# A change to a kernel

A Trainium2 kernel in Tile for eight cores. Each change is traced through the code before it is run; then its result is given, and at the end why.

## The inputs

From the reference program:

~~~python
D_MODEL = 1024
BATCH = 1
SEQ = 1024
DEPTH = 1
CHUNK = 64
Q_BLOCK = 128
PLE_DIM = 256
GLA_HEADS = 4
GLA_DK = D_MODEL // 8
GLA_DV = D_MODEL // 4
GLA_LOWRANK = 16
GLA_TAU = 16.0
SB_HEADS = 8
SB_DH = D_MODEL // 8
GLA_QK = GLA_HEADS * GLA_DK
GLA_V = GLA_HEADS * GLA_DV
SB_W = SB_HEADS * SB_DH
EPS = 1e-6
kernel_name = "hybrid_gla_stickbreak_gated_block"
_drawn_inputs = setup_float32
def setup_float32(seed: int = 0) -> dict:
    key = jax.random.key(0)
    ks = jax.random.split(key, 16)
    d_in = _d_in()
    f32 = jnp.float32
    def nrm(k, shape, fan_in):
        return jax.random.normal(k, shape, f32) * (fan_in ** -0.5)
    def gain(k, shape):
        return 1.0 + 0.05 * jax.random.normal(k, shape, f32)
    return {
        "x": jax.random.normal(ks[0], (BATCH, SEQ, D_MODEL), f32),
        "p": jax.random.normal(ks[1], (DEPTH, BATCH, SEQ, PLE_DIM), f32),
        "g_mix": gain(ks[2], (DEPTH, D_MODEL)),
        "w_in": nrm(ks[3], (DEPTH, D_MODEL, d_in), D_MODEL),
        "w_alpha": nrm(ks[4], (DEPTH, GLA_LOWRANK, GLA_QK), GLA_LOWRANK),
        "b_alpha": 0.5 + 0.1 * jax.random.normal(ks[5], (DEPTH, GLA_QK), f32),
        "g_gla_out": gain(ks[6], (DEPTH, GLA_HEADS, GLA_DV)),
        "w_out_gla": nrm(ks[7], (DEPTH, GLA_V, D_MODEL), GLA_V),
        "w_out_sb": nrm(ks[8], (DEPTH, SB_W, D_MODEL), SB_W),
        "w_out": nrm(ks[9], (DEPTH, D_MODEL, D_MODEL), D_MODEL),
        "g_ple": gain(ks[10], (DEPTH, D_MODEL)),
        "w_ple_gate": nrm(ks[11], (DEPTH, D_MODEL, D_MODEL), D_MODEL),
        "w_ple": nrm(ks[12], (DEPTH, PLE_DIM, D_MODEL), PLE_DIM),
        "g_final": gain(ks[13], (D_MODEL,)),
    }
def setup_float32(seed=0):
    import zlib
    import numpy as np
    out = dict(_drawn_inputs(seed))
    spreads = {}
    factors = {'b_alpha': 4.586, 'g_gla_out': 3.976, 'g_ple': 20.903}
    for name, (base, spread) in spreads.items():
        noise = np.random.default_rng([zlib.crc32(name.encode()), seed]).standard_normal(out[name].shape)
        drawn = base * np.exp(spread * noise) if base else spread * noise
        out[name] = __import__('jax').numpy.asarray(drawn.astype(out[name].dtype))
    for name, factor in factors.items():
        out[name] = (out[name] * factor).astype(out[name].dtype)
    return out
def setup_inputs():
    return {k: jnp.asarray(v).astype(jnp.bfloat16) for k, v in setup_float32(0).items()}
~~~

## The kernel

This version passes the check below.

~~~python
import numpy as np
import concourse.bass as bass
import concourse.tile as tile
from concourse import libnrt, mybir
from concourse.masks import make_identity
from concourse.kernels.custom_comms.mesh import (
    tile_mesh_allgather_device,
    tile_mesh_alltoall_device,
)
BF = mybir.dt.bfloat16
F16 = mybir.dt.float16
F32 = mybir.dt.float32
ACTF = mybir.ActivationFunctionType
ALU = mybir.AluOpType
GROUPS = [list(range(8))]
EPS = 1e-6
OFF_QA, OFF_KA, OFF_VA, OFF_LR, OFF_GA = 0, 512, 1024, 2048, 2064
OFF_QB, OFF_KB, OFF_VB, OFF_GB, OFF_M = 3088, 4112, 5136, 6160, 7184
def input_shard_spec():
    pair = ("core_a", "core_b")
    return {
        "w_alpha": (None, None, pair),
        "b_alpha": (None, pair),
        "g_gla_out": (None, pair, None),
    }
def kernel(tc, ins, outs):
    nc = tc.nc
    out = outs[0]
    x_d = ins["x"][0]
    p_d = ins["p"][0, 0]
    w_in = ins["w_in"][0].rearrange("(k p) c -> p k c", p=128)
    pid = nc.sync.partition_id()
    half = pid % 2
    head = pid // 2
    vpid = nc.vector.partition_id()
    from contextlib import ExitStack
    with ExitStack() as st:
        cp = st.enter_context(tc.sbuf_pool(name="const", bufs=1))
        wp = st.enter_context(tc.sbuf_pool(name="wts", bufs=1))
        big = st.enter_context(tc.sbuf_pool(name="big", bufs=1))
        KB = 1024
        RX, RM, RH, RW, RT = 0, 16 * KB, 48 * KB, 64 * KB, 86 * KB
        RB = 94 * KB
        sp = st.enter_context(tc.sbuf_pool(name="sp", bufs=1))
        sb = st.enter_context(tc.sbuf_pool(name="sb", bufs=3))
        pacc = st.enter_context(tc.psum_pool(name="pacc", bufs=3))
        pz = st.enter_context(tc.psum_pool(name="pz", bufs=4))
        po = st.enter_context(tc.psum_pool(name="po", bufs=1))
        xt = []
        def xload(i):
            t = big.tile([128, 1024], BF, name=f"xt{i}", offset=RX + i * 2 * KB)
            nc.sync.dma_start(out=t[:], in_=x_d[i * 128:(i + 1) * 128, :])
            xt.append(t)
        wnext = [RW]
        def wload(off, n, name):
            t = big.tile([128, 8, n], BF, name=name, offset=wnext[0])
            wnext[0] += 16 * n
            nc.sync.dma_start(out=t[:], in_=w_in[:, :, bass.ds(off, n)])
            return t
        hT = big.tile([128, 8, 1024], BF, name="hT", offset=RH)
        pm = cp.tile([8, 128], BF, name="pm")
        prow = cp.tile([11, 128], BF, name="prow")
        xload(0)
        nc.sync.dma_start(out=pm[:], in_=ins["g_mix"][0].rearrange("(k p) -> k p", p=128))
        xload(1)
        xload(2)
        xload(3)
        wgb = wload(OFF_GB + pid * 128, 128, "wgb")
        wkb = wload(OFF_KB + pid * 128, 128, "wkb")
        wqb = wload(OFF_QB + pid * 128, 128, "wqb")
        nc.sync.dma_start_transpose(hT[:, :, 512:1024], x_d[512:1024, :])
        xload(4)
        xload(5)
        xload(6)
        xload(7)
        wga = wload(OFF_GA + head * 256, 256, "wga")
        nc.sync.dma_start(out=prow[0:8, :], in_=ins["g_ple"][0].rearrange("(k p) -> k p", p=128))
        nc.sync.dma_start(out=prow[8:9, :], in_=ins["b_alpha"][:, :])
        nc.sync.dma_start(out=prow[9:11, :], in_=ins["g_gla_out"][0, 0].rearrange("(b p) -> b p", p=128))
        wvb = wload(OFF_VB + pid * 128, 128, "wvb")
        wva = big.tile([128, 8, 272], BF, name="wva", offset=wnext[0])
        wnext[0] += 8 * 272 * 2
        nc.sync.dma_start(out=wva[:, :, 0:256], in_=w_in[:, :, bass.ds(OFF_VA + head * 256, 256)])
        nc.sync.dma_start(out=wva[:, :, 256:272], in_=w_in[:, :, OFF_LR:OFF_LR + 16])
        wal = wp.tile([16, 128], BF, name="wal")
        nc.sync.dma_start(out=wal[:], in_=ins["w_alpha"][0])
        wka = wload(OFF_KA + head * 128, 128, "wka")
        wqa = wload(OFF_QA + head * 128, 128, "wqa")
        x_own = sp.tile([128, 1024], BF, name="x_own")
        p_own = sp.tile([128, 256], BF, name="p_own")
        for a in range(2):
            nc.sync.dma_start(out=x_own[a * 64:(a + 1) * 64, :], in_=x_d[bass.ds(pid * 64 + a * 512, 64), :])
            nc.sync.dma_start(out=p_own[a * 64:(a + 1) * 64, :], in_=p_d[bass.ds(pid * 64 + a * 512, 64), :])
        flag_t = nc.inline_tensor(np.tile(np.array([[0.0], [1.0]], np.float32), (4, 128)).reshape(8, 128), name="flagtab")
        flag = cp.tile([128, 1], F32, name="flag")
        nc.sync.dma_start(out=flag[:], in_=flag_t[bass.ds(pid, 1), :].rearrange("o p -> p o"))
        wm = big.tile([128, 8, 2048], BF, name="wm", offset=RM)
        nc.sync.dma_start(out=wm[:], in_=w_in[:, :, OFF_M:OFF_M + 2048])
        def wfull(key, name, k=8, off=None, later=None):
            t = wp.tile([128, k, 1024], BF, name=name) if off is None else big.tile([128, k, 1024], BF, name=name, offset=off)
            i = nc.sync.dma_start(out=t[:], in_=ins[key][0].rearrange("(k p) c -> p k c", p=128))
            if later is not None:
                tc.add_manual_dep(i.ins, later.ins.name, mybir.DependencyInfo(mybir.DependencyClass.Sync, mybir.DependencyReason.DATA),
                                  reason="exchange before weights")
            return t
        wpl = wfull("w_ple", "wpl", 2)
        wos = wfull("w_out_sb", "wos")
        gfin = cp.tile([128, 1024], BF, name="gfin")
        nc.sync.dma_start(out=gfin[:], in_=ins["g_final"][:].unsqueeze(0).to_broadcast([128, 1024]))
        ident = cp.tile([128, 128], BF, name="ident")
        make_identity(nc, ident[:])
        ones = cp.tile([128, 128], BF, name="ones")
        nc.gpsimd.memset(ones[:], 1.0)
        mhalf = cp.tile([128, 1], F32, name="mhalf")
        nc.gpsimd.memset(mhalf[:], -0.5)
        nc.scalar.preload_act_table_set("silu_and_others")
        def rows_to_cols(rows, n, name):
            pt = pz.tile([128, 8, 128], BF, name="pt", tag="z")
            nc.tensor.transpose(pt[:, 0, 0:(n + 1) // 2 * 2][:, 0:n], rows[:], ident[0:n, 0:n])
            c = cp.tile([128, n], F32, name=name)
            nc.vector.tensor_copy(out=c[:], in_=pt[:, 0, 0:n])
            return c
        NOSYNC = mybir.DependencyInfo(mybir.DependencyClass.NoSync, mybir.DependencyReason.DATA)
        def after(inst, *prev):
            for q in prev:
                tc.add_manual_dep(inst.ins, q.ins.name, NOSYNC, reason="activation table order")
            return inst
        silu_insts, sp_insts, exp_insts, pre = [], [], [], []
        def act_sp(**kw):
            sp_insts.append(after(nc.scalar.activation(func=ACTF.Softplus, **kw), pre[0]))
        def act_el(**kw):
            i = after(nc.scalar.activation(**kw), pre[1])
            exp_insts.append(i)
            return i
        hTo = sp.tile([128, 8, 128], BF, name="hTo")
        ssx = cp.tile([128, 8], F32, name="ssx")
        rsn = cp.tile([128, 8], F32, name="rsn")
        rsB = sp.tile([128, 1024], F32, name="rsB")
        def tr_tile(i):
            pt = pz.tile([128, 8, 128], BF, name="pt", tag="z")
            for k in range(8):
                nc.tensor.transpose(pt[:, k, :], xt[i][:, k * 128:(k + 1) * 128], ident[:])
            return pt
        def gain_hT(hf):
            for k in range(8):
                h = hT[:, k, hf * 512:(hf + 1) * 512]
                nc.vector.tensor_scalar(out=h, in0=h, scalar1=gm[:, k:k + 1], scalar2=None, op0=ALU.mult)
        def sumsq_tile(i):
            junk = sb.tile([128, 1024], BF, name="junk", bufs=1)
            nc.scalar.activation(out=junk[:], in_=xt[i][:], func=ACTF.Square, accum_out=ssx[:, i:i + 1])
        def rs_diag(hf):
            sl = slice(hf * 4, hf * 4 + 4)
            nc.gpsimd.tensor_scalar(out=rsn[:, sl], in0=ssx[:, sl], scalar1=1.0 / 1024, scalar2=EPS, op0=ALU.mult, op1=ALU.add)
            nc.gpsimd.tensor_tensor(out=rsn[:, sl], in0=rsn[:, sl], in1=mhalf[:].to_broadcast([128, 4]), op=ALU.pow)
            rhi = cp.tile([128, 4], BF, name=f"rhi{hf}")
            nc.gpsimd.tensor_copy(out=rhi[:], in_=rsn[:, sl])
            rlo = cp.tile([128, 4], BF, name=f"rlo{hf}")
            nc.gpsimd.tensor_tensor(out=rlo[:], in0=rsn[:, sl], in1=rhi[:], op=ALU.subtract)
            dg = sb.tile([128, 2, 4, 128], BF, name="dg", tag="dgh", bufs=1)
            for part, r, eng in ((0, rhi, nc.vector), (1, rlo, nc.gpsimd)):
                eng.tensor_tensor(out=dg[:, part], in0=ident[:].unsqueeze(1).to_broadcast([128, 4, 128]),
                                  in1=r[:].unsqueeze(2).to_broadcast([128, 4, 128]), op=ALU.mult)
            return dg
        def rs_row(hf, dg, scalar):
            ps = po.tile([128, 512], F32, name="oT")
            for part in range(2):
                nc.tensor.matmul(ps[:], lhsT=ones[:], rhs=dg[:, part].rearrange("p a b -> p (a b)"), start=(part == 0), stop=(part == 1))
            if scalar:
                nc.scalar.copy(out=rsB[:, hf * 512:(hf + 1) * 512], in_=ps[:])
            else:
                nc.vector.tensor_copy(out=rsB[:, hf * 512:(hf + 1) * 512], in_=ps[:])
        def projT(w, col, m, src, lo, n=512, z=False):
            ps = pz.tile([128, 512], F32, name="z", tag="z") if z else pacc.tile([128, 512], F32, name="acc")
            for k in range(8):
                nc.tensor.matmul(ps[:m, :n], lhsT=w[:, k, col:col + m], rhs=src[:, k, lo:lo + n],
                                 start=(k == 0), stop=(k == 7))
            return ps
        xoff = [RX]
        def xtmp(name):
            t = big.tile([128, 512], F32, name=name, offset=xoff[0])
            xoff[0] += 2 * KB
            return t
        def silu_from(ps, rsb, name):
            g = xtmp(name + "_g")
            nc.vector.tensor_tensor(out=g[:], in0=ps, in1=rsb, op=ALU.mult)
            r = sp.tile([128, 512], BF, name=name)
            silu_insts.append(nc.scalar.activation(out=r[:], in_=g[:], func=ACTF.Silu))
            return r
        scale = 128.0 ** -0.5
        sgb, sga = [], []
        qTb = sp.tile([128, 1024], BF, name="qTb")
        kTb = sp.tile([128, 1024], BF, name="kTb")
        def sb_gate(hf, ps):
            sgb.append(silu_from(ps[:], rsB[:, hf * 512:(hf + 1) * 512], f"sgb{hf}"))
        def sb_k(hf, ps):
            sl = slice(hf * 512, (hf + 1) * 512)
            nc.vector.tensor_tensor(out=kTb[:, sl], in0=ps[:], in1=rsB[:, sl], op=ALU.mult)
        def sb_q(hf, ps):
            sl = slice(hf * 512, (hf + 1) * 512)
            nc.vector.scalar_tensor_tensor(out=qTb[:, sl], in0=ps[:], scalar=scale, in1=rsB[:, sl], op0=ALU.mult, op1=ALU.mult)
        ntri = cp.tile([128, 128], F16, name="ntri")
        nc.gpsimd.memset(ntri[:], -1.0)
        nc.gpsimd.affine_select(out=ntri[:], in_=ntri[:], compare_op=ALU.is_ge, fill=0.0, base=0,
                                pattern=[[-1, 128]], channel_multiplier=1)
        nones = cp.tile([128, 128], F16, name="nones")
        nc.gpsimd.memset(nones[:], -1.0)
        m01 = cp.tile([128, 128], F16, name="m01")
        nc.gpsimd.memset(m01[:], 1.0)
        nc.gpsimd.affine_select(out=m01[:], in_=m01[:], compare_op=ALU.is_gt, fill=0.0, base=0,
                                pattern=[[1, 128]], channel_multiplier=-1)
        mneg = cp.tile([128, 128], BF, name="mneg")
        nc.gpsimd.memset(mneg[:], 0.0)
        nc.gpsimd.affine_select(out=mneg[:], in_=mneg[:], compare_op=ALU.is_gt, fill=-1e30, base=0,
                                pattern=[[1, 128]], channel_multiplier=-1)
        mpast = cp.tile([128, 4, 128], mybir.dt.int8, name="mpast")
        mfut = cp.tile([128, 4, 128], mybir.dt.int8, name="mfut")
        tm = sb.tile([128, 4, 128], BF, name="tm", tag="q2", bufs=2)
        nc.gpsimd.memset(tm[:], 1.0)
        nc.gpsimd.affine_select(out=tm[:], in_=tm[:], compare_op=ALU.is_ge, fill=0.0, base=0,
                                pattern=[[0, 4], [1, 128]], channel_multiplier=-1)
        nc.gpsimd.memset(tm[0:64, :, 64:128], 0.0)
        nc.gpsimd.tensor_copy(out=mpast[:], in_=tm[:])
        tm2 = sb.tile([128, 4, 128], BF, name="tm2", tag="q2", bufs=2)
        nc.gpsimd.memset(tm2[:], 1.0)
        nc.gpsimd.affine_select(out=tm2[:], in_=tm2[:], compare_op=ALU.is_gt, fill=0.0, base=0,
                                pattern=[[0, 4], [-1, 128]], channel_multiplier=1)
        nc.gpsimd.memset(tm2[64:128, :, 0:64], 0.0)
        nc.gpsimd.tensor_copy(out=mfut[:], in_=tm2[:])
        rmask = cp.tile([128, 8, 64], BF, name="rmask")
        nc.gpsimd.memset(rmask[:], 1.0)
        nc.gpsimd.memset(rmask[:, :, 0:1], 0.0)
        epsb = cp.tile([128, 1], F32, name="epsb")
        nc.gpsimd.memset(epsb[:], EPS)
        warm = big.tile([128, 512], BF, name="warm", offset=RB)
        nc.vector.memset(warm[:], 0.0)
        def warm_up(n):
            ps = po.tile([128, 512], F32, name="oT")
            for _ in range(n):
                nc.tensor.matmul(ps[:], lhsT=warm[:, 0:128], rhs=warm[:], start=True, stop=True)
        hTh = big.tile([128, 8, 512], BF, name="hTh", offset=RT)
        rsBh = sp.tile([128, 512], F32, name="rsBh")
        rsnh = cp.tile([128, 4], F32, name="rsnh")
        st_all = sp.tile([128, 8, 256], BF, name="st_all")
        rso = cp.tile([128, 128], F32, name="rso")
        h2 = lambda n: bass.ds((vpid % 2) * n, n)
        with tc.manual_schedule(engines={mybir.EngineType.PE, mybir.EngineType.Activation, mybir.EngineType.DVE, mybir.EngineType.Pool}):
            warm_up(5)
            gm = rows_to_cols(pm, 8, "gm")
            sumsq_tile(0)
            for i in range(4):
                pt = tr_tile(i)
                nc.vector.tensor_copy(out=hT[:, :, i * 128:(i + 1) * 128], in_=pt[:])
            gain_hT(0)
            sumsq_tile(1)
            sumsq_tile(2)
            sumsq_tile(3)
            warm_up(4)
            ps_g = projT(wgb, 0, 128, hT, 0)
            ps_k = projT(wkb, 0, 128, hT, 0)
            dg = rs_diag(0)
            ps_q = projT(wqb, 0, 128, hT, 0)
            rs_row(0, dg, scalar=True)
            gain_hT(1)
            sb_gate(0, ps_g)
            sb_k(0, ps_k)
            sb_q(0, ps_q)
            sumsq_tile(4)
            sumsq_tile(5)
            sumsq_tile(6)
            sumsq_tile(7)
            ps_g = projT(wgb, 0, 128, hT, 512, z=True)
            ps_k = projT(wkb, 0, 128, hT, 512, z=True)
            nc.vector.tensor_copy(out=hTh[:], in_=hT[:, :, h2(512)])
            nc.vector.tensor_copy(out=hTo[:].rearrange("p k (a t) -> p k a t", a=2),
                                  in_=hT[:].rearrange("p k (a t) -> p k a t", a=2)[:, :, :, bass.ds(vpid * 64, 64)])
            dg = rs_diag(1)
            ps_q = projT(wqb, 0, 128, hT, 512, z=True)
            ps_ga = [projT(wga, 0, 128, hTh, 0, z=True)]
            nc.gpsimd.memset(st_all[:, 0, 0:1], 0.0)
            rs_row(1, dg, scalar=False)
            ps_ga.append(projT(wga, 128, 128, hTh, 0))
            sb_gate(1, ps_g)
            sb_k(1, ps_k)
            nc.vector.tensor_copy(out=rsBh[:], in_=rsB[:, h2(512)])
            nc.vector.tensor_copy(out=rsnh[:], in_=rsn[:, h2(4)])
            sb_q(1, ps_q)
            nc.vector.tensor_copy(out=rso[:].rearrange("p (a t) -> p a t", a=2),
                                  in_=rsB[:].rearrange("p (a t) -> p a t", a=2)[:, :, bass.ds(vpid * 64, 64)])
            for b in range(2):
                sga.append(silu_from(ps_ga[b][:], rsBh[:], f"sga{b}"))
            pcol = rows_to_cols(prow, 11, "pcol")
            gple, bal, gg = pcol[:, 0:8], pcol[:, 8:9], pcol[:, 9:11]
            pre.append(after(nc.scalar.preload_act_table_set("softplus"), *silu_insts))
        vb = sp.tile([128, 8, 128], BF, name="vb")
        def sb_v(b2):
            ps = pacc.tile([128, 512], F32, name="acc")
            for bb in range(4):
                b = b2 * 4 + bb
                for k in range(8):
                    nc.tensor.matmul(ps[:, bb * 128:(bb + 1) * 128], lhsT=hT[:, k, b * 128:(b + 1) * 128],
                                     rhs=wvb[:, k, :], start=(k == 0 and bb == 0), stop=(k == 7), skip_group_check=True)
            nc.vector.tensor_tensor(out=vb[:, b2 * 4:b2 * 4 + 4, :], in0=ps[:].rearrange("p (a b) -> p a b", b=128),
                                    in1=rsn[:, b2 * 4:b2 * 4 + 4].unsqueeze(2).to_broadcast([128, 4, 128]), op=ALU.mult)
        sendB = sp.tile([128, 8, 128], BF, name="sendB")
        sendA = sp.tile([128, 8, 128], BF, name="sendA")
        def block(g, j):
            t0 = max(512 * g, 128 * j)
            return t0, 512 * (g + 1) - t0, t0 - 512 * g, 128 * j >= 512 * g
        def sb_z(g, j):
            t0, n, _, _ = block(g, j)
            z = pz.tile([128, 512], F32, name="z", tag="z")
            nc.tensor.matmul(z[:, :n], lhsT=kTb[:, j * 128:(j + 1) * 128], rhs=qTb[:, t0:t0 + n], start=True, stop=True,
                             skip_group_check=True)
            return z
        Ls = {}
        def sb_logs(g):
            for j in range(4 * g + 3, -1, -1):
                t0, n, o0, diag = block(g, j)
                z = sb_z(g, j)
                L = sp.tile([128, n], F16, name=f"L{g}_{j}")
                act_sp(out=L[:], in_=z[:, :n])
                if diag:
                    nc.vector.tensor_tensor(out=L[:, 0:128], in0=L[:, 0:128], in1=m01[:], op=ALU.mult)
                Ls[g, j] = L
        def sb_attend(g):
            oT = po.tile([128, 512], F32, name="oT")
            jmax = 4 * g + 3
            lacc = None
            for j in range(jmax, -1, -1):
                t0, n, o0, diag = block(g, j)
                z = sb_z(g, j)
                L = Ls[g, j]
                if diag:
                    nc.tensor.matmul(z[:, 0:128], lhsT=ident[:], rhs=mneg[:], start=False, stop=True, skip_group_check=True)
                nc.tensor.matmul(z[:, :n], lhsT=ntri[:], rhs=L[:], start=False, stop=True, skip_group_check=True)
                if lacc is not None:
                    la, c0 = lacc
                    nc.tensor.matmul(z[:, c0 - o0:n], lhsT=nones[:], rhs=la[:, c0:512], start=False, stop=True, skip_group_check=True)
                w = sb.tile([128, 512], BF, name="w", tag="w", bufs=3)
                act_el(out=w[:, :n], in_=z[:, :n], func=ACTF.Exp)
                if j > 0:
                    nla = sb.tile([128, 512], F16, name="lacc", tag="lacc", bufs=3)
                    if lacc is None:
                        nc.vector.tensor_copy(out=nla[:, o0:512], in_=L[:])
                    else:
                        nc.vector.tensor_tensor(out=nla[:, c0:512], in0=la[:, c0:512], in1=L[:, c0 - o0:n], op=ALU.add)
                        if c0 > o0:
                            nc.vector.tensor_copy(out=nla[:, o0:c0], in_=L[:, 0:c0 - o0])
                    lacc = (nla, o0)
                nc.tensor.matmul(oT[:, o0:o0 + n], lhsT=vb[:, j, :], rhs=w[:, :n], start=(j == jmax), stop=(j == 0),
                                 skip_group_check=True)
            nc.vector.tensor_tensor(out=sendB[:, :, g * 64:64 + g * 64], in0=oT[:].rearrange("p (s t) -> p s t", t=64),
                                    in1=sgb[g][:].rearrange("p (s t) -> p s t", t=64), op=ALU.mult)
        sm = big.tile([128, 4, 512], BF, name="sm", offset=RW + 8 * KB)
        def blocksT(ps, js, w, act, fresh):
            for i, j in enumerate(js):
                for k in range(8):
                    nc.tensor.matmul(ps[:, i * 128:(i + 1) * 128], lhsT=w(k, j), rhs=act(k),
                                     start=(fresh and i == 0 and k == 0), stop=(k == 7), skip_group_check=True)
        def m_proj(q, z=False):
            ps = pz.tile([128, 512], F32, name="z", tag="z") if z else pacc.tile([128, 512], F32, name="acc")
            blocksT(ps, range(4), lambda k, j: wm[:, k, (4 * q + j) * 128:(4 * q + j + 1) * 128], lambda k: hTo[:, k, :], True)
            nc.vector.tensor_tensor(out=sm[:, q, :].rearrange("p (j t) -> p j t", j=4), in0=ps[:].rearrange("p (j t) -> p j t", j=4),
                                    in1=rso[:].unsqueeze(1).to_broadcast([128, 4, 128]), op=ALU.mult)
        nbal = cp.tile([128, 1], F32, name="nbal")
        nc.gpsimd.tensor_scalar(out=nbal[:], in0=bal, scalar1=-1.0, scalar2=None, op0=ALU.mult)
        va = sp.tile([128, 4, 256], BF, name="va")
        lrN = cp.tile([128, 4, 16], BF, name="lrN")
        for b in range(4):
            if b == 2:
                sb_logs(0)
            ps = pacc.tile([128, 512], F32, name="acc")
            for k in range(8):
                nc.tensor.matmul(ps[:, 0:272], lhsT=hTh[:, k, b * 128:(b + 1) * 128], rhs=wva[:, k, :], start=(k == 0), stop=(k == 7))
            nc.vector.tensor_scalar(out=lrN[:, b, :], in0=ps[:, 256:272], scalar1=rsnh[:, b:b + 1], scalar2=None, op0=ALU.mult)
            nc.vector.tensor_scalar(out=va[:, b, :], in0=ps[:, 0:256], scalar1=rsnh[:, b:b + 1], scalar2=None, op0=ALU.mult)
        ptl = pz.tile([128, 8, 128], BF, name="pt", tag="z")
        for b in range(4):
            nc.tensor.transpose(ptl[0:16, b, :], lrN[:, b, :], ident[:])
        lrT = big.tile([16, 512], BF, name="lrT", offset=RX + 14 * KB)
        nc.vector.tensor_copy(out=lrT[:], in_=ptl[0:16, 0:4, :].rearrange("p a b -> p (a b)"))
        ups = pacc.tile([128, 512], F32, name="acc")
        nc.tensor.matmul(ups[:], lhsT=wal[:], rhs=lrT[:], start=True, stop=True)
        xoff[0] = RX
        spt = xtmp("spt")
        act_sp(out=spt[:], in_=ups[:], scale=-1.0, bias=nbal[:])
        sb_logs(1)
        kps = projT(wka, 0, 128, hTh, 0)
        kn = big.tile([128, 512], F32, name="kn", offset=RX + 10 * KB)
        nc.vector.tensor_tensor(out=kn[:], in0=kps[:], in1=rsBh[:], op=ALU.mult)
        qps = projT(wqa, 0, 128, hTh, 0)
        qn = big.tile([128, 512], F32, name="qn", offset=RX + 12 * KB)
        nc.vector.scalar_tensor_tensor(out=qn[:], in0=qps[:], scalar=scale, in1=rsBh[:], op0=ALU.mult, op1=ALU.mult)
        pre.append(after(nc.scalar.preload_act_table_set("natural_log_exp_and_others"), *sp_insts))
        cs = big.tile([128, 8, 64], F32, name="cs", offset=RX + 8 * KB)
        cs2 = cs[:].rearrange("p a b -> p (a b)")
        nc.vector.tensor_tensor_scan(out=cs2, data0=rmask[:].rearrange("p a b -> p (a b)"), data1=spt[:],
                                     initial=0.0, op0=ALU.mult, op1=ALU.add)
        eb = sp.tile([128, 8, 64], F32, name="eb")
        enb = sp.tile([128, 8, 64], F32, name="enb")
        eb2 = eb[:].rearrange("p a b -> p (a b)")
        enb2 = enb[:].rearrange("p a b -> p (a b)")
        act_el(out=enb2, in_=cs2, func=ACTF.Exp, scale=1.0 / 16)
        act_el(out=eb2, in_=cs2, func=ACTF.Exp, scale=-1.0 / 16)
        ctot = cp.tile([128, 8], F32, name="ctot")
        nc.vector.tensor_copy(out=ctot[:], in_=cs[:, :, 63])
        cinc = cp.tile([128, 9], F32, name="cinc")
        nc.vector.memset(cinc[:, 0:1], 0.0)
        onesf = cp.tile([128, 8], F32, name="onesf")
        nc.vector.memset(onesf[:], 1.0)
        nc.vector.tensor_tensor_scan(out=cinc[:, 1:9], data0=onesf[:], data1=ctot[:], initial=0.0,
                                     op0=ALU.mult, op1=ALU.add)
        dpre = cp.tile([128, 8], F32, name="dpre")
        act_el(out=dpre[:], in_=cinc[:, 0:8], func=ACTF.Exp, scale=-1.0 / 16)
        kd = sp.tile([128, 512], BF, name="kd")
        ki = sp.tile([128, 512], BF, name="ki")
        nc.vector.tensor_tensor(out=kd[:], in0=kn[:], in1=enb2, op=ALU.mult)
        ke = sp.tile([128, 8, 64], BF, name="ke")
        nc.vector.tensor_tensor(out=ke[:], in0=kd[:].rearrange("p (a b) -> p a b", b=64),
                                in1=eb[:, :, 63:64].to_broadcast([128, 8, 64]), op=ALU.mult)
        nc.gpsimd.tensor_tensor(out=ki[:], in0=kn[:], in1=eb2, op=ALU.mult)
        sb_v(0)
        ke2 = ke[:].rearrange("p a b -> p (a b)")
        keT = sp.tile([128, 2, 4, 128], BF, name="keT")
        nc.gpsimd.memset(keT[:], 0.0)
        ptk = pz.tile([128, 8, 128], BF, name="pt", tag="z")
        for b in range(4):
            nc.tensor.transpose(ptk[:, b, :], ke2[:, b * 128:(b + 1) * 128], ident[:])
        for cc in range(2):
            nc.vector.tensor_copy(out=keT[cc * 64:(cc + 1) * 64, cc], in_=ptk[cc * 64:(cc + 1) * 64, 0:4, :])
        sb_v(1)
        Sf = [None]
        Sb = sp.tile([128, 9, 256], BF, name="Sb")
        for c2 in range(4):
            kv = pacc.tile([128, 512], F32, name="acc")
            for cc in range(2):
                nc.tensor.matmul(kv[:, cc * 256:(cc + 1) * 256], lhsT=keT[:, cc, c2, :],
                                 rhs=va[:, c2, :], start=True, stop=True, skip_group_check=True)
            for cc in range(2):
                n = c2 * 2 + cc
                Sn = sb.tile([128, 256], F32, name="Sn", bufs=2)
                if n == 0:
                    nc.vector.tensor_copy(out=Sn[:], in_=kv[:, 0:256])
                else:
                    nc.vector.scalar_tensor_tensor(out=Sn[:], in0=Sf[0][:], scalar=eb[:, n, 63:64],
                                                   in1=kv[:, cc * 256:(cc + 1) * 256], op0=ALU.mult, op1=ALU.add)
                nc.gpsimd.tensor_copy(out=Sb[:, n + 1, :], in_=Sn[:])
                Sf[0] = Sn
        st_mine = sp.tile([128, 256], BF, name="st_mine")
        nc.gpsimd.tensor_copy(out=st_mine[:], in_=Sb[:, 8, :])
        tile_mesh_allgather_device(tc, st_all[:], st_mine[:], "R p f -> S p R f", replica_groups=GROUPS)
        qd = sp.tile([128, 512], BF, name="qd")
        qi = sp.tile([128, 512], BF, name="qi")
        qD = sp.tile([128, 8, 64], BF, name="qD")
        nc.vector.tensor_tensor(out=qd[:], in0=qn[:], in1=eb2, op=ALU.mult)
        nc.gpsimd.tensor_tensor(out=qi[:], in0=qn[:], in1=enb2, op=ALU.mult)
        nc.vector.tensor_tensor(out=qD[:], in0=qd[:].rearrange("p (a b) -> p a b", b=64),
                                in1=dpre[:].unsqueeze(2).to_broadcast([128, 8, 64]), op=ALU.mult)
        attn = sp.tile([128, 4, 128], BF, name="attn")
        nc.gpsimd.memset(attn[:], 0.0)
        for (kk, qq, mm) in ((kd, qd, mpast), (ki, qi, mfut)):
            pp = pacc.tile([128, 512], F32, name="acc")
            for b in range(4):
                nc.tensor.matmul(pp[:, b * 128:(b + 1) * 128], lhsT=kk[:, b * 128:(b + 1) * 128],
                                 rhs=qq[:, b * 128:(b + 1) * 128], start=True, stop=True, skip_group_check=True)
            nc.vector.copy_predicated(out=attn[:].rearrange("p a b -> p (a b)"),
                                      mask=mm[:].rearrange("p a b -> p (a b)"), data=pp[:])
        sb_attend(0)
        sb_attend(1)
        recvB = big.tile([128, 8, 128], BF, name="recvB", offset=RB)
        tile_mesh_alltoall_device(tc, recvB[:], sendB[:], replica_groups=GROUPS)
        s8 = sp.tile([128, 256], BF, name="s8")
        recvA = big.tile([128, 8, 128], BF, name="recvA", offset=RB + 2 * KB)
        ops = []
        sq = []
        with tc.manual_schedule(engines={mybir.EngineType.PE, mybir.EngineType.DVE}):
            m_proj(2, z=True)
            m_proj(3, z=True)
            s8_inst = nc.vector.tensor_scalar(out=s8[:].unsqueeze(1), in0=st_all[:, bass.ds((vpid // 2) * 2, 1), :], scalar1=flag[:], scalar2=None, op0=ALU.mult)
            os_ = []
            for b in range(2):
                o = pacc.tile([128, 512], F32, name="acc")
                os_.append(o)
                for blk in range(4):
                    nc.tensor.matmul(o[:, blk * 128:(blk + 1) * 128], lhsT=va[:, blk, b * 128:(b + 1) * 128],
                                     rhs=attn[:, blk, :], start=(blk == 0), stop=False, skip_group_check=True)
                for n in range(1, 8):
                    nc.tensor.matmul(o[:, n * 64:(n + 1) * 64], lhsT=Sb[:, n, b * 128:(b + 1) * 128],
                                     rhs=qd[:, n * 64:(n + 1) * 64], start=False, stop=False, skip_group_check=True)
            for b in range(2):
                o = os_[b]
                nc.tensor.matmul(o[:], lhsT=s8[:, b * 128:(b + 1) * 128], rhs=qD[:].rearrange("p a b -> p (a b)"),
                                 start=False, stop=True, skip_group_check=True)
                q2 = sb.tile([128, 512], BF, name="q2", bufs=2)
                nc.scalar.activation(out=q2[:], in_=o[:], func=ACTF.Square)
                of = sb.tile([128, 512], F32, name="of", tag="t32", bufs=3)
                nc.vector.scalar_tensor_tensor(out=of[:], in0=o[:], scalar=gg[:, b:b + 1], in1=sga[b][:], op0=ALU.mult, op1=ALU.mult)
                ops.append(of)
                sq.append(q2)
            m_proj(0, z=True)
            ssp = pacc.tile([128, 512], F32, name="acc")
            for b in range(2):
                nc.tensor.matmul(ssp[:], lhsT=ones[:], rhs=sq[b][:], start=(b == 0), stop=(b == 1))
            rsg = sb.tile([128, 512], F32, name="rsg", tag="t32", bufs=3)
            act_el(out=rsg[:], in_=ssp[:], func=ACTF.Ln, scale=1.0 / 256, bias=epsb[:])
            act_el(out=rsg[:], in_=rsg[:], func=ACTF.Exp, scale=-0.5)
            for b in range(2):
                nc.vector.tensor_tensor(out=sendA[:, :, b * 64:(b + 1) * 64], in0=ops[b][:].rearrange("p (s t) -> p s t", t=64),
                                        in1=rsg[:].rearrange("p (s t) -> p s t", t=64), op=ALU.mult)
            m_proj(1, z=True)
            pT = sp.tile([128, 2, 128], BF, name="pT")
            pt = pz.tile([128, 8, 128], BF, name="pt", tag="z")
            for k in range(2):
                nc.tensor.transpose(pt[:, k, :], p_own[:, k * 128:(k + 1) * 128], ident[:])
            nc.vector.tensor_copy(out=pT[:], in_=pt[:, 0:2, :])
            ple = big.tile([128, 1024], BF, name="ple", offset=RW + 20 * KB)
            for hf in range(2):
                ps = pacc.tile([128, 512], F32, name="acc")
                for k in range(2):
                    nc.tensor.matmul(ps[:], lhsT=pT[:, k, :], rhs=wpl[:, k, hf * 512:(hf + 1) * 512], start=(k == 0), stop=(k == 1))
                nc.vector.tensor_copy(out=ple[:, hf * 512:(hf + 1) * 512], in_=ps[:])
        tile_mesh_alltoall_device(tc, recvA[:], sendA[:], replica_groups=GROUPS)
        rA = big.tile([128, 4, 2, 2, 64], BF, name="rA", offset=RT)
        for a in range(2):
            rA_inst = nc.gpsimd.tensor_copy(out=rA[:, :, :, a, :],
                                  in_=recvA[:].rearrange("p (h a) f -> p h a f", a=2)[:, :, a, :].rearrange("p h (b t) -> p h b t", b=2))
        wog = wfull("w_out_gla", "wog", off=RX)
        wo = wfull("w_out", "wo", off=RH, later=s8_inst)
        wpg = wfull("w_ple_gate", "wpg", off=RM, later=rA_inst)
        for q in (2, 3, 0, 1):
            after(nc.scalar.activation(out=sm[:, q, :], in_=sm[:, q, :], func=ACTF.Sigmoid), *exp_insts)
        mgT = big.tile([128, 8, 128], BF, name="mgT", offset=RW + 14 * KB)
        uT = big.tile([128, 8, 128], BF, name="uT", offset=RW + 18 * KB)
        t2s = []
        for hf in range(2):
            pb = pacc.tile([128, 512], F32, name="acc")
            blocksT(pb, range(4), lambda k, j: wos[:, k, (4 * hf + j) * 128:(4 * hf + j + 1) * 128], lambda k: recvB[:, k, :], True)
            t2 = big.tile([128, 512], F32, name=f"t2{hf}", offset=RW + (4 + 2 * hf) * KB)
            nc.vector.tensor_tensor(out=t2[:], in0=pb[:], in1=sm[:, 2 + hf, :], op=ALU.mult)
            t2s.append(t2)
        qs = [slice(q * 256, (q + 1) * 256) for q in range(4)]
        def banks():
            return [pz.tile([128, 512], F32, name="z", tag="z") for _ in range(2)]
        def quarter(ps, q):
            return ps[q][:, 0:256] if len(ps) == 4 else ps[q % 2][:, (q // 2) * 256:(q // 2) * 256 + 256]
        def mm(ps, q, ks, lhs, w, fresh):
            for k in ks:
                nc.tensor.matmul(quarter(ps, q), lhsT=lhs(k), rhs=w[:, k, qs[q]],
                                 start=(fresh and k == 0 and q < (4 if len(ps) == 4 else 2)), stop=(k == 7), skip_group_check=True)
        def transpose_q(dst, src, q, gain):
            pt = pacc.tile([128, 2, 128], BF, name="ptq", tag="acc")
            for k in range(2):
                nc.tensor.transpose(pt[:, k, :], src[:, (q * 2 + k) * 128:(q * 2 + k + 1) * 128], ident[:])
            nc.vector.tensor_tensor(out=dst[:, q * 2:q * 2 + 2, :], in0=pt[:],
                                    in1=gain[:, q * 2:q * 2 + 2].unsqueeze(2).to_broadcast([128, 2, 128]), op=ALU.mult)
        def chained(ps, srcT, src, w, gain, fresh, done):
            L = lambda k: srcT[:, k, :]
            for q in range(4):
                mm(ps, q, (0, 1), L, w, fresh)
            if src is not None:
                transpose_q(srcT, src, 2, gain)
            for q in range(4):
                mm(ps, q, (2, 3), L, w, fresh)
            if src is not None:
                transpose_q(srcT, src, 3, gain)
            mm(ps, 0, (4, 5), L, w, fresh)
            if len(ps) == 2:
                mm(ps, 2, (4, 5), L, w, fresh)
            else:
                mm(ps, 1, (4, 5), L, w, fresh)
            mm(ps, 0, (6, 7), L, w, fresh)
            done(0)
            if len(ps) == 4:
                mm(ps, 1, (6, 7), L, w, fresh)
                done(1)
                for q in range(2, 4):
                    mm(ps, q, (4, 5, 6, 7), L, w, fresh)
                    done(q)
                return
            mm(ps, 1, (4, 5, 6, 7), L, w, fresh)
            done(1)
            mm(ps, 2, (6, 7), L, w, fresh)
            done(2)
            mm(ps, 3, (4, 5, 6, 7), L, w, fresh)
            done(3)
        x1 = banks()
        for hf in range(2):
            for q in (hf, hf + 2):
                nc.tensor.matmul(quarter(x1, q), lhsT=ident[:], rhs=x_own[:, qs[q]], start=(q < 2), stop=False, skip_group_check=True)
        xb = big.tile([128, 1024], BF, name="xb", offset=RW + 16 * KB)
        x2 = big.tile([128, 1024], F32, name="x2", offset=RW + 4 * KB)
        x2g = big.tile([128, 1024], F32, name="x2g", offset=RW)
        yo = big.tile([128, 1024], BF, name="yo", offset=RT + 6 * KB)
        s1 = cp.tile([128, 3], F32, name="s1")
        nc.gpsimd.memset(s1[:, 2:3], EPS)
        s2 = cp.tile([128, 4], F32, name="s2")
        nc.gpsimd.memset(s2[:, 3:4], EPS)
        ss2 = cp.tile([128, 2], F32, name="ss2")
        def sumsq(src, acc):
            junk = sb.tile([128, 1024], BF, name="junk", bufs=1)
            nc.scalar.activation(out=junk[:, 0:256], in_=src, func=ACTF.Square, scale=1.0 / 32, accum_out=acc)
        def rsqrt4(parts, name):
            t = cp.tile([128, 1], F32, name=name)
            nc.vector.tensor_reduce(out=t[:], in_=parts[:], op=ALU.add, axis=mybir.AxisListType.X)
            nc.gpsimd.tensor_tensor(out=t[:], in0=t[:], in1=mhalf[:], op=ALU.pow)
            return t
        def x1_done(q):
            nc.vector.tensor_copy(out=xb[:, qs[q]], in_=quarter(x1, q))
            if q == 3:
                for b in range(2):
                    junk = sb.tile([128, 1024], BF, name="junk", bufs=1)
                    nc.scalar.activation(out=junk[:, 0:512], in_=x1[b][:], func=ACTF.Square, scale=1.0 / 32, accum_out=s1[:, b:b + 1])
            if q >= 2:
                transpose_q(uT, xb, q - 2, gple)
        with tc.manual_schedule(engines={mybir.EngineType.PE}):
            pa = banks()
            for q in range(4):
                blocksT(quarter(pa, q), (2 * q, 2 * q + 1), lambda k, j: wog[:, k, j * 128:(j + 1) * 128],
                        lambda k: rA[:, k // 2, k % 2, :, :].rearrange("p a t -> p (a t)"), q < 2)
                c = slice((q % 2) * 256, (q % 2) * 256 + 256)
                t1 = sb.tile([128, 256], F32, name="t1", bufs=2)
                nc.vector.tensor_tensor(out=t1[:], in0=quarter(pa, q), in1=sm[:, q // 2, c], op=ALU.mult)
                nc.vector.tensor_tensor(out=mgT[:, 2 * q:2 * q + 2, :], in0=t1[:].rearrange("p (j t) -> p j t", j=2),
                                        in1=t2s[q // 2][:, c].rearrange("p (j t) -> p j t", j=2), op=ALU.add)
            chained(x1, mgT, None, wo, None, False, x1_done)
            pg = banks() + [po.tile([128, 512], F32, name="oT"), pacc.tile([128, 512], F32, name="acc")]
            rs1 = rsqrt4(s1, "rs1")
            es = {}
            def gate_done(q):
                es[q] = big.tile([128, 256], F32, name=f"e{q}", offset=RW + (8 + q) * KB)
                nc.scalar.activation(out=es[q][:], in_=quarter(pg, q), func=ACTF.Sigmoid, scale=rs1[:])
            chained(pg, uT, xb, wpg, gple, True, gate_done)
        with tc.manual_schedule(engines={mybir.EngineType.Activation, mybir.EngineType.DVE, mybir.EngineType.Pool}):
            def gated(q, eng):
                eng.tensor_tensor(out=es[q][:], in0=es[q][:], in1=ple[:, qs[q]], op=ALU.mult)
            def added(q):
                nc.vector.tensor_tensor(out=x2[:, qs[q]], in0=es[q][:], in1=quarter(x1, q), op=ALU.add)
                if q < 3:
                    sumsq(x2[:, qs[q]], s2[:, q:q + 1])
            def gained(q, eng):
                eng.tensor_tensor(out=x2g[:, qs[q]], in0=x2[:, qs[q]], in1=gfin[:, qs[q]], op=ALU.mult)
            gated(0, nc.vector)
            gated(1, nc.gpsimd)
            added(0)
            gated(2, nc.vector)
            added(1)
            gained(0, nc.gpsimd)
            added(2)
            gated(3, nc.vector)
            added(3)
            gained(1, nc.gpsimd)
            nc.vector.tensor_reduce(out=ss2[:, 0:1], in_=s2[:], op=ALU.add, axis=mybir.AxisListType.X)
            junk = sb.tile([128, 1024], BF, name="junkv", tag="dgh", bufs=1)
            nc.vector.tensor_tensor_reduce(out=junk[:, 0:256], in0=x2[:, qs[3]], in1=x2[:, qs[3]], scale=1.0 / 1024,
                                           scalar=ss2[:, 0:1], op0=ALU.mult, op1=ALU.add, accum_out=ss2[:, 1:2])
            rs2 = cp.tile([128, 1], F32, name="rs2")
            nc.gpsimd.tensor_tensor(out=rs2[:], in0=ss2[:, 1:2], in1=mhalf[:], op=ALU.pow)
            gained(2, nc.vector)
            gained(3, nc.vector)
            nc.scalar.mul(out=yo[:, 0:448], in_=x2g[:, 0:448], mul=rs2[:])
            nc.vector.tensor_scalar(out=yo[:, 448:1024], in0=x2g[:, 448:1024], scalar1=rs2[:], scalar2=None, op0=ALU.mult)
        yall = big.tile([128, 8, 1024], BF, name="yall", offset=RM + 16 * KB)
        o4 = out[0].rearrange("(a r j) d -> a j r d", a=2, j=64)
        NP, RP = 8, 16
        with tc.collective(replica_groups=GROUPS, shared_outs=[yall[:]], sems=NP) as cc:
            for arm in tc.SwitchCoreId([mybir.EngineType.Pool], n=128):
                r = arm.logical % 8
                node0 = arm.logical - r
                phys = [libnrt.logical_to_physical_core_id(node0 + q, arm.node_id_4) for q in range(8)]
                if r == 0:
                    cc.wait_entry_barrier(synchronizes=[])
                    tot = sum(bin(libnrt.get_dma_mask_from_physical(phys[c], phys[0])).count("1") for c in range(1, 8))
                    for q in range(NP):
                        cc.wait_inc(cc.sems[q], tot, acquire=[yall[q * RP:(q + 1) * RP]])
                else:
                    pa = libnrt.PhysicalAddress.from_phys(phys[0])
                    mask = libnrt.get_dma_mask_from_physical(phys[r], phys[0])
                    for q in range(NP):
                        rows = slice(q * RP, (q + 1) * RP)
                        cc.remote_dma(yall[rows, r, :], yo[rows, :], remote_sem=cc.sems[q],
                                      pid=pa.pnc, routing_id=pa.rid, dma_engine_mask=mask)
        for arm in tc.SwitchCoreId([mybir.EngineType.SP], n=128):
            if arm.logical % 8 == 0:
                for a in range(2):
                    nc.sync.dma_start(out=o4[a][:, 0, :], in_=yo[a * 64:(a + 1) * 64, :])
                for q in range(NP):
                    a, j0 = q * RP // 64, q * RP % 64
                    nc.sync.dma_start(out=o4[a][j0:j0 + RP, 1:8, :], in_=yall[q * RP:(q + 1) * RP, 1:8, :])
~~~

## The check

Each version is built for the chip and then run in the instruction-level simulator with its race detector on. The run must end, and the outputs must be finite and agree with the reference within bounds. A version can fail by a data race, a semaphore race, a deadlock, NaN or inf, wrong values, a read of memory that it has not written, or a refusal by the build. The simulator fills memory that was never written with NaN and refuses most reads of bytes that still belong to an earlier tile. Tile gives a tile its slot at its first write; tiles of one tag take their slots in the order in which the code first writes them, while other ready work may be reordered; a deadlock over slots is found when the kernel is built. The race detector takes semaphore waits and drains, with what follows from them, as order. Queue order serves between TensorE's matmuls and transposes, except in the row-tile case below; on another engine it does not order a compute instruction's write after an earlier compute instruction's read, whatever the distance. It also counts as data races, when nothing orders them, two engines on one PSUM bank and 32-partition quadrant, reads included; two matmuls from different row tiles of one tiling mode into one bank and quadrant; and two Pool instructions in which different Q7 cores both read or both write the same 16 partitions, the cores being counted from each operand's start partition. A wait on an engine's compute instruction covers its earlier compute instructions. Most reads of SBUF or PSUM bytes last written under another tensor's name are refused, padding included.

## Change 1, to the kernel above

~~~diff
--- before.py
+++ after.py
@@ -261,13 +261,13 @@
             ps_q = projT(wqb, 0, 128, hT, 0)
             rs_row(0, dg, scalar=True)
             gain_hT(1)
-            sb_gate(0, ps_g)
-            sb_k(0, ps_k)
-            sb_q(0, ps_q)
             sumsq_tile(4)
             sumsq_tile(5)
             sumsq_tile(6)
             sumsq_tile(7)
+            sb_gate(0, ps_g)
+            sb_k(0, ps_k)
+            sb_q(0, ps_q)
             ps_g = projT(wgb, 0, 128, hT, 512, z=True)
             ps_k = projT(wkb, 0, 128, hT, 512, z=True)
             nc.vector.tensor_copy(out=hTh[:], in_=hT[:, :, h2(512)])
@@ -474,6 +474,17 @@
         ops = []
         sq = []
         with tc.manual_schedule(engines={mybir.EngineType.PE, mybir.EngineType.DVE}):
+            pT = sp.tile([128, 2, 128], BF, name="pT")
+            pt = pz.tile([128, 8, 128], BF, name="pt", tag="z")
+            for k in range(2):
+                nc.tensor.transpose(pt[:, k, :], p_own[:, k * 128:(k + 1) * 128], ident[:])
+            nc.vector.tensor_copy(out=pT[:], in_=pt[:, 0:2, :])
+            ple = big.tile([128, 1024], BF, name="ple", offset=RW + 20 * KB)
+            for hf in range(2):
+                ps = pacc.tile([128, 512], F32, name="acc")
+                for k in range(2):
+                    nc.tensor.matmul(ps[:], lhsT=pT[:, k, :], rhs=wpl[:, k, hf * 512:(hf + 1) * 512], start=(k == 0), stop=(k == 1))
+                nc.vector.tensor_copy(out=ple[:, hf * 512:(hf + 1) * 512], in_=ps[:])
             m_proj(2, z=True)
             m_proj(3, z=True)
             s8_inst = nc.vector.tensor_scalar(out=s8[:].unsqueeze(1), in0=st_all[:, bass.ds((vpid // 2) * 2, 1), :], scalar1=flag[:], scalar2=None, op0=ALU.mult)
@@ -508,17 +519,6 @@
                 nc.vector.tensor_tensor(out=sendA[:, :, b * 64:(b + 1) * 64], in0=ops[b][:].rearrange("p (s t) -> p s t", t=64),
                                         in1=rsg[:].rearrange("p (s t) -> p s t", t=64), op=ALU.mult)
             m_proj(1, z=True)
-            pT = sp.tile([128, 2, 128], BF, name="pT")
-            pt = pz.tile([128, 8, 128], BF, name="pt", tag="z")
-            for k in range(2):
-                nc.tensor.transpose(pt[:, k, :], p_own[:, k * 128:(k + 1) * 128], ident[:])
-            nc.vector.tensor_copy(out=pT[:], in_=pt[:, 0:2, :])
-            ple = big.tile([128, 1024], BF, name="ple", offset=RW + 20 * KB)
-            for hf in range(2):
-                ps = pacc.tile([128, 512], F32, name="acc")
-                for k in range(2):
-                    nc.tensor.matmul(ps[:], lhsT=pT[:, k, :], rhs=wpl[:, k, hf * 512:(hf + 1) * 512], start=(k == 0), stop=(k == 1))
-                nc.vector.tensor_copy(out=ple[:, hf * 512:(hf + 1) * 512], in_=ps[:])
         tile_mesh_alltoall_device(tc, recvA[:], sendA[:], replica_groups=GROUPS)
         rA = big.tile([128, 4, 2, 2, 64], BF, name="rA", offset=RT)
         for a in range(2):
@@ -584,9 +584,6 @@
             mm(ps, 3, (4, 5, 6, 7), L, w, fresh)
             done(3)
         x1 = banks()
-        for hf in range(2):
-            for q in (hf, hf + 2):
-                nc.tensor.matmul(quarter(x1, q), lhsT=ident[:], rhs=x_own[:, qs[q]], start=(q < 2), stop=False, skip_group_check=True)
         xb = big.tile([128, 1024], BF, name="xb", offset=RW + 16 * KB)
         x2 = big.tile([128, 1024], F32, name="x2", offset=RW + 4 * KB)
         x2g = big.tile([128, 1024], F32, name="x2g", offset=RW)
@@ -594,8 +591,7 @@
         s1 = cp.tile([128, 3], F32, name="s1")
         nc.gpsimd.memset(s1[:, 2:3], EPS)
         s2 = cp.tile([128, 4], F32, name="s2")
-        nc.gpsimd.memset(s2[:, 3:4], EPS)
-        ss2 = cp.tile([128, 2], F32, name="ss2")
+        junkv = sb.tile([128, 1024], BF, name="junkv", tag="dgh", bufs=1)
         def sumsq(src, acc):
             junk = sb.tile([128, 1024], BF, name="junk", bufs=1)
             nc.scalar.activation(out=junk[:, 0:256], in_=src, func=ACTF.Square, scale=1.0 / 32, accum_out=acc)
@@ -605,13 +601,16 @@
             nc.gpsimd.tensor_tensor(out=t[:], in0=t[:], in1=mhalf[:], op=ALU.pow)
             return t
         def x1_done(q):
-            nc.vector.tensor_copy(out=xb[:, qs[q]], in_=quarter(x1, q))
+            nc.vector.tensor_tensor(out=xb[:, qs[q]], in0=quarter(x1, q), in1=x_own[:, qs[q]], op=ALU.add)
             if q == 3:
                 for b in range(2):
                     junk = sb.tile([128, 1024], BF, name="junk", bufs=1)
-                    nc.scalar.activation(out=junk[:, 0:512], in_=x1[b][:], func=ACTF.Square, scale=1.0 / 32, accum_out=s1[:, b:b + 1])
+                    nc.scalar.activation(out=junk[:, 0:512], in_=xb[:, b * 512:(b + 1) * 512], func=ACTF.Square, scale=1.0 / 32,
+                                         accum_out=s1[:, b:b + 1])
             if q >= 2:
                 transpose_q(uT, xb, q - 2, gple)
+        def to_x1(q, src):
+            nc.tensor.matmul(quarter(x1, q), lhsT=ident[:], rhs=src, start=False, stop=True, skip_group_check=True)
         with tc.manual_schedule(engines={mybir.EngineType.PE}):
             pa = banks()
             for q in range(4):
@@ -622,41 +621,43 @@
                 nc.vector.tensor_tensor(out=t1[:], in0=quarter(pa, q), in1=sm[:, q // 2, c], op=ALU.mult)
                 nc.vector.tensor_tensor(out=mgT[:, 2 * q:2 * q + 2, :], in0=t1[:].rearrange("p (j t) -> p j t", j=2),
                                         in1=t2s[q // 2][:, c].rearrange("p (j t) -> p j t", j=2), op=ALU.add)
-            chained(x1, mgT, None, wo, None, False, x1_done)
+            chained(x1, mgT, None, wo, None, True, x1_done)
             pg = banks() + [po.tile([128, 512], F32, name="oT"), pacc.tile([128, 512], F32, name="acc")]
             rs1 = rsqrt4(s1, "rs1")
             es = {}
+            gd = {}
             def gate_done(q):
-                es[q] = big.tile([128, 256], F32, name=f"e{q}", offset=RW + (8 + q) * KB)
+                es[q] = big.tile([128, 256], BF, name=f"e{q}", offset=RW + 8 * KB + q * 512)
+                gd[q] = big.tile([128, 256], BF, name=f"gd{q}", offset=RW + 10 * KB + q * 512)
                 nc.scalar.activation(out=es[q][:], in_=quarter(pg, q), func=ACTF.Sigmoid, scale=rs1[:])
             chained(pg, uT, xb, wpg, gple, True, gate_done)
+            for q in range(4):
+                to_x1(q, x_own[:, qs[q]])
+            to_x1(3, gd[3][:])
         with tc.manual_schedule(engines={mybir.EngineType.Activation, mybir.EngineType.DVE, mybir.EngineType.Pool}):
-            def gated(q, eng):
-                eng.tensor_tensor(out=es[q][:], in0=es[q][:], in1=ple[:, qs[q]], op=ALU.mult)
+            def gated(q):
+                nc.vector.tensor_tensor(out=gd[q][:], in0=es[q][:], in1=ple[:, qs[q]], op=ALU.mult)
             def added(q):
-                nc.vector.tensor_tensor(out=x2[:, qs[q]], in0=es[q][:], in1=quarter(x1, q), op=ALU.add)
-                if q < 3:
-                    sumsq(x2[:, qs[q]], s2[:, q:q + 1])
+                nc.vector.tensor_tensor(out=x2[:, qs[q]], in0=gd[q][:], in1=quarter(x1, q), op=ALU.add)
             def gained(q, eng):
                 eng.tensor_tensor(out=x2g[:, qs[q]], in0=x2[:, qs[q]], in1=gfin[:, qs[q]], op=ALU.mult)
-            gated(0, nc.vector)
-            gated(1, nc.gpsimd)
+            gated(0)
+            gated(1)
             added(0)
-            gated(2, nc.vector)
+            gated(2)
             added(1)
+            gated(3)
+            added(2)
             gained(0, nc.gpsimd)
-            added(2)
-            gated(3, nc.vector)
-            added(3)
             gained(1, nc.gpsimd)
-            nc.vector.tensor_reduce(out=ss2[:, 0:1], in_=s2[:], op=ALU.add, axis=mybir.AxisListType.X)
-            junk = sb.tile([128, 1024], BF, name="junkv", tag="dgh", bufs=1)
-            nc.vector.tensor_tensor_reduce(out=junk[:, 0:256], in0=x2[:, qs[3]], in1=x2[:, qs[3]], scale=1.0 / 1024,
-                                           scalar=ss2[:, 0:1], op0=ALU.mult, op1=ALU.add, accum_out=ss2[:, 1:2])
-            rs2 = cp.tile([128, 1], F32, name="rs2")
-            nc.gpsimd.tensor_tensor(out=rs2[:], in0=ss2[:, 1:2], in1=mhalf[:], op=ALU.pow)
+            sumsq(x2[:, qs[0]], s2[:, 0:1])
+            sumsq(x2[:, qs[1]], s2[:, 1:2])
+            sumsq(quarter(x1, 3), s2[:, 2:3])
+            nc.vector.tensor_tensor_reduce(out=junkv[:, 0:256], in0=x2[:, qs[2]], in1=x2[:, qs[2]], scale=1.0 / 1024,
+                                           scalar=EPS, op0=ALU.mult, op1=ALU.add, accum_out=s2[:, 3:4])
+            nc.vector.tensor_tensor(out=x2g[:, qs[3]], in0=quarter(x1, 3), in1=gfin[:, qs[3]], op=ALU.mult)
+            rs2 = rsqrt4(s2, "rs2")
             gained(2, nc.vector)
-            gained(3, nc.vector)
             nc.scalar.mul(out=yo[:, 0:448], in_=x2g[:, 0:448], mul=rs2[:])
             nc.vector.tensor_scalar(out=yo[:, 448:1024], in0=x2g[:, 448:1024], scalar1=rs2[:], scalar2=None, op0=ALU.mult)
         yall = big.tile([128, 8, 1024], BF, name="yall", offset=RM + 16 * KB)
~~~

### Trace

1. The diff, in order.
   - Hunk 1: `sumsq_tile(4..7)` moves above `sb_gate/sb_k/sb_q(0)`; it touches `xt[4..7]`, `junk`, `ssx` and the Activation order.
   - Hunks 2 and 3: the `pT`/`pt`/`ple` block moves to the head of the PE+DVE schedule; tags `z` and `acc`, and bytes RW+20..22 KB.
   - Hunk 4: the identity matmuls that seeded `x1` with `x_own` go.
   - Hunk 5: the `s2[:, 3:4]` memset and `ss2` go; `junkv` is created early under tag `dgh`.
   - Hunk 6: `x1_done` adds `x_own` into `xb`, the squares read `xb`, and `to_x1` appears.
   - Hunk 7: `chained(x1, ..., True, ...)`; `es` becomes bf16; `gd` is new at RW+10 KB; five `to_x1` matmuls end the PE schedule.
   - Hunk 8: the tail uses `gd`, `quarter(x1, 3)` and `s2` with four written columns.

2. Hunk 1. Does the new Activation order wait on something later? Activation now runs the `rsB` copy, squares 4 to 7, then `Silu`. The squares need `xt[4..7]`, loaded by `xload(4)` to `xload(7)`. `sgb0_g` lies at RX+0..2 KB, which is `xt0`; `xt4` starts at RX+8 KB, so no unread square input is overwritten. DVE order is unchanged because `sumsq_tile` is Activation only. The three `acc` tiles wait a little longer for readers, while the next projections use `z=True` and do not need them. No cycle.

3. Hunks 2 and 3, space. `wnext` advances 16*n bytes: `wgb` +0, `wkb` +2 KB, `wqb` +4 KB, `wga` +6..10 KB, `wvb` +10..12 KB, `wva` 4352 bytes to +16.25 KB, `wka` to +18.25 KB, `wqa` to +20.25 KB. `ple` at +20..22 KB overlaps the last 256 bytes of `wqa`, whose reader `qps = projT(wqa, ...)` comes earlier in the code, so the overlap is a tracked write after read. `sm` is +8..12 KB and `mgT` +14..16 KB; neither meets `ple`.

4. Hunks 2 and 3, slots. `pt` takes one of four `z` slots, freed by the `pT` copy; then the two `acc` tiles are each freed by a `ple` copy. PE issues transposes, four matmuls, then `m_proj(2)`; DVE issues `pT`, `ple` halves, then the `sm` multiply, in the same order. `p_own` and `wpl` are loaded by DMAs issued far above and depend on nothing in this block. The order is consistent on both engines.

5. Hunk 4 with `fresh=True`. Does each quarter of `x1` start correctly? `start=(fresh and k == 0 and q < 2)`: q=0, k=0 starts bank 0; q=1, k=0 starts bank 1; q=2, k=0 has no start and finds its columns' bits cleared, so it overwrites; q=3 likewise in bank 1. All four come before any k=2. The Trainium skill's PSUM page allows this: the first matmul of a bank clears, and later groups on disjoint columns find clear bits. The sums of q=0..3 then run to k=7 correctly.

6. Slots of tag `z` at the end: first writes are now `pa` (2), `x1` (2), `pg` (2). `pg` needs `pa`'s two slots, released after the `t1` multiplies, which do not depend on `pg`. Four slots suffice.

7. Hunk 6. `xb[:, qs[q]] = quarter(x1, q) + x_own` has one PSUM and one SBUF input on DVE, which is legal. The square at q=3 reads `xb[:, 0:512]` and `[512:1024]`, all four quarters written by then. `s1[:, 2:3]` is still set to EPS. `transpose_q` uses `xb` as before.

8. Hunk 7, `to_x1(q, x_own)`. With `start=False` onto set bits it adds `x_own` to the projection. `x1_done` read the unseeded sum earlier in the code, so the add is ordered behind that read. Afterwards `x1` holds projection plus `x_own` once, as the tail needs.

9. Hunk 7, `gd`. Each tile is 256*2 = 512 bytes: `gd[3]` occupies RW+10 KB+1536 .. RW+12 KB, and `es` RW+8..10 KB. Both lie in `sm`'s bytes, last read by the `t1` multiplies (`sm[:, q // 2, c]`) and `t2` multiplies. Who writes `gd[3]`? `gate_done` only creates it: `gd[q] = big.tile(...)`, and its one instruction writes `es[q]`. The sole writer is `gated(q)`: `out=gd[q][:]`, in the next `with` block.

10. Who reads `gd[3]` first? `to_x1(3, gd[3][:])` stands at the end of the PE block, before `gated(3)` is called. Could the two schedules swap them? Dependencies follow the access history as instructions are traced: the matmul is recorded as a reader with no earlier writer, and `gated(3)` becomes a write after that read, so it is held until the matmul finishes. The separate engine lists do not reverse this. `gated(0..2)` precede only DVE readers and raise no such case; q=3 is the only `gd` read by PE.

11. What does the matmul then meet? Its `rhs` bytes were last written as `sm` (quarter 3: the fourth 1 KB of `sm` is +11..12 KB, and `gd[3]` is +11.5..12 KB, columns 256..511 of `sm[:, 3, :]`). They carry finite sigmoid data under another tile's name. `gd[3]` has no first write, so no claim on them exists. The simulator refuses such a read, before a wrong sum reaches the output. How a builder treats a read of an unplaced tile is not printed.

12. Remaining tail, briefly. `s2` columns 0, 1 and 2 come from `sumsq`, column 3 from the reduce with `scalar=EPS`, all before `rsqrt4(s2)`. `x2[:, qs[3]]` is no longer written, and nothing reads it: `x2g` quarter 3 comes from `quarter(x1, 3)`. Activation and DVE both read `x1` bank 1, but Tile serialises same-bank pairs of two engines. `junkv` is first written by the reduce, after the last `dg` reader. These close.

13. Weighing. The moved blocks and the unseeded `x1` hold. The one fault is certain on every schedule: `to_x1(3, gd[3][:])` precedes the only write of `gd[3]` in trace order. The forecast is a refused read of bytes still belonging to `sm`; a build-time stop over the unplaced tile is the less likely form, and wrong values would follow only if the read were allowed.

Verdict before the run: it reads memory that it has not written, or goes out of bounds (chance of passing: 4 in 100).

### Result

The version read memory that it had not written, or went out of bounds.

~~~text
concourse.bass_interp.WorkerFailure: Worker process crashed during simulation: 1 (exit code 1), 2 (exit code 1), 3 (exit code 1), 4 (exit code 1), 5 (exit code 1), 6 (exit code 1), 7 (exit code 1), 8 (exit code 1)
Worker 1 raised RuntimeError: Attempt to read data for sbuf tensor gd3_1369 (id: 191) accessed memory that's potentially conflicting with
- sm_456 (line 354, id: 85)
(The other workers' errors are in this exception's `raised`, and on stderr.)
~~~

## Trying a fix

Steps 9 to 11 found it: gd3_1369 (id 191) is read by `to_x1(3, gd[3][:])` over bytes of sm_456 (line 354, id 85), before `gated(3)` writes it. The repair must trace that matmul after `gated(3)` and before both reads of `quarter(x1, 3)`.

~~~diff
--- before.py
+++ after.py
@@ -634,5 +634,4 @@
             for q in range(4):
                 to_x1(q, x_own[:, qs[q]])
-            to_x1(3, gd[3][:])
         with tc.manual_schedule(engines={mybir.EngineType.Activation, mybir.EngineType.DVE, mybir.EngineType.Pool}):
             def gated(q):
@@ -648,4 +647,5 @@
             added(1)
             gated(3)
+            to_x1(3, gd[3][:])
             added(2)
             gained(0, nc.gpsimd)
~~~

The matmul now depends on `gated(3)`, and the square and gain of `quarter(x1, 3)` depend on the matmul. PE is not in this block's list, but earlier blocks also issue on unlisted engines. No slot or byte is added. The matmul shares a bank with `added(1)`, a tracked pair on disjoint columns. Left over are the bf16 rounding of `es` and `gd`, and the immediate `scalar=EPS` in the reduce, which the failed run never reached. Chance of passing: 88 in 100.

The patched version passed the check.

The run confirms that the read of `gd[3]` now follows its write; the patched version was not run on a chip. This cures the fault with no surplus order: the matmul must wait for the product anyway, and the change stays whole. "Both reads of `quarter(x1, 3)`" fits only the tail; `x1_done(3)` is a third read and stays ahead. `added(0)` to `added(2)` already follow their `gd` writers, so no other place needs mending.

## Why change 1 failed

Tile gives a tile its slot at its first write, and most reads of bytes that still belong to an earlier tile are refused; the check states this. Before the change no PE instruction read the gate product: `gated` and `added` took it through `es` in code order.

By the code a chip would be harmed too (not run): the matmul would add old `sm` values to quarter 3 of `x1` in place of the gate product, and that quarter feeds `x2g` and the output.

The trace in hindsight. Steps 9 to 11 decided it. The failing run settles the doubt in steps 11 and 13 about the builder: the program was built and ran until the simulator stopped it. The passing run agrees with step 12, which expected the rest of the tail to hold: in the patched version `s2` column 3 still comes from the reduce with `scalar=EPS`, and all four columns are written before `rsqrt4(s2, "rs2")`.

Recounted: `wqa` ends at 20.25 KB, so the overlap with `ple` is 256 bytes; the bytes of `gd[3]` and `sm` agree.

One remark in step 2 is false, without effect on the verdict: the three `acc` tiles do not wait longer for readers. Their readers are the DVE multiplies of `sb_gate`, `sb_k` and `sb_q`, whose order is unchanged and whose `rsB` copy still precedes the squares; only the `Silu` is delayed. Step 1 also miscounts: the diff prints seven hunks, and its "Hunk 8" is the end of the seventh.

To carry over. When a change feeds a new tile to a matmul in one manual schedule and computes that tile in a later one, find the tile's first write in code order and confirm that it precedes the read.
